# A change to a kernel

A Trainium2 kernel in Tile. Each change is traced through the code before it is run; then its result is given, and at the end why.

## The inputs

From the reference program:

~~~python
D_MODEL = 1024
BATCH = 1
SEQ = 512
DEPTH = 2
N_MIXERS = 2
N_CONV_LAYERS = (DEPTH + N_MIXERS - 1) // N_MIXERS
N_NSA_LAYERS = DEPTH // N_MIXERS
D_FF = 2816
CONV_WIDTH = 3
NSA_HEADS = 16
HEAD_DIM = D_MODEL // NSA_HEADS
NSA_GROUPS = 4
HEADS_PER_GROUP = NSA_HEADS // NSA_GROUPS
KV_DIM = NSA_GROUPS * HEAD_DIM
CMP_BLOCK = 32
CMP_STRIDE = 16
CMP_HIDDEN = 256
SEL_BLOCK = 64
SEL_TOP_N = 16
WINDOW = 512
Q_BLOCK = 128
REL_BUCKETS = 32
REL_MAX_DIST = 128
NSA_IN_DIM = NSA_HEADS * HEAD_DIM + 6 * KV_DIM + 3 * NSA_HEADS
RMS_EPS = 1e-6
NEG_INF = -1e30
FORCE = 1e9
HALF = 0.5
kernel_name = "hybrid_conv_nsa_macaron_adaln"
_drawn_inputs = setup_inputs
def setup_inputs(seed: int = 0) -> dict:
    key = jax.random.key(seed)
    ks = jax.random.split(key, 20)
    f32 = jnp.float32
    def nrm(k, shape, s):
        return jax.random.normal(k, shape, dtype=f32) * s
    return {
        "x": nrm(ks[0], (BATCH, SEQ, D_MODEL), 1.0),
        "c": nrm(ks[1], (BATCH, D_MODEL), 1.0),
        "norm_g": 1.0 + nrm(ks[2], (DEPTH, 3, D_MODEL), 0.02),
        "ada_w": nrm(ks[3], (DEPTH, D_MODEL, 9 * D_MODEL), 0.5 * D_MODEL ** -0.5),
        "ada_b": nrm(ks[4], (DEPTH, 9 * D_MODEL), 0.02),
        "ffn_w_in": nrm(ks[5], (DEPTH, 2, D_MODEL, 2 * D_FF), D_MODEL ** -0.5),
        "ffn_w_out": nrm(ks[6], (DEPTH, 2, D_FF, D_MODEL), D_FF ** -0.5),
        "conv_w_in": nrm(ks[7], (N_CONV_LAYERS, D_MODEL, 3 * D_MODEL), D_MODEL ** -0.5),
        "conv_w": nrm(ks[8], (N_CONV_LAYERS, CONV_WIDTH, D_MODEL), CONV_WIDTH ** -0.5),
        "conv_w_out": nrm(ks[9], (N_CONV_LAYERS, D_MODEL, D_MODEL), D_MODEL ** -0.5),
        "nsa_w_in": nrm(ks[10], (N_NSA_LAYERS, D_MODEL, NSA_IN_DIM), D_MODEL ** -0.5),
        "nsa_cmp_pos": nrm(ks[11], (N_NSA_LAYERS, CMP_BLOCK, HEAD_DIM), 0.5),
        "nsa_cmp_w1": nrm(ks[12], (N_NSA_LAYERS, 2, CMP_BLOCK * HEAD_DIM, CMP_HIDDEN), (CMP_BLOCK * HEAD_DIM) ** -0.5),
        "nsa_cmp_w2": nrm(ks[13], (N_NSA_LAYERS, 2, CMP_HIDDEN, HEAD_DIM), CMP_HIDDEN ** -0.5),
        "nsa_q_gain": 1.0 + nrm(ks[14], (N_NSA_LAYERS, HEAD_DIM), 0.02),
        "nsa_k_gain": 1.0 + nrm(ks[15], (N_NSA_LAYERS, 3, HEAD_DIM), 0.02),
        "nsa_w_out": nrm(ks[16], (N_NSA_LAYERS, D_MODEL, D_MODEL), D_MODEL ** -0.5),
        "rel_bias": nrm(ks[17], (REL_BUCKETS, NSA_HEADS), 0.5),
    }
def setup_inputs(seed=0):
    import zlib
    import numpy as np
    out = dict(_drawn_inputs(seed))
    spreads = {}
    factors = {'norm_g': 3.944,
     'nsa_q_gain': 62.695,
     'nsa_k_gain': 63.512,
     'rel_bias': 23.434,
     'nsa_cmp_pos': 7.433}
    for name, (base, spread) in spreads.items():
        noise = np.random.default_rng([zlib.crc32(name.encode()), seed]).standard_normal(out[name].shape)
        drawn = base * np.exp(spread * noise) if base else spread * noise
        out[name] = __import__('jax').numpy.asarray(drawn.astype(out[name].dtype))
    for name, factor in factors.items():
        out[name] = (out[name] * factor).astype(out[name].dtype)
    return out
~~~

## The kernel

This version passes the check below. Parts that the changes do not touch are left out, as marked.

~~~python
import math
from contextlib import ExitStack
import numpy as np
import concourse.bass as bass
import concourse.tile as tile
from concourse import mybir
from concourse.masks import make_identity
from concourse._compat import with_exitstack
F32 = mybir.dt.float32
F32R = mybir.dt.float32r
I32 = mybir.dt.int32
AF = mybir.ActivationFunctionType
ALU = mybir.AluOpType
AX = mybir.AxisListType
PSUM = bass.MemoryType.PSUM
DRAM = bass.MemoryType.DRAM
P = 128
D = 1024
T = 512
HT = T // 2
KD = D // P
FF = 2816
NJ = FF // P
PARTS = ((0, 8), (8, 15), (15, 22))
FOUR = ((0, 6), (6, 12), (12, 18), (18, 22))
NB = T // P
CW = 256
HD = 64
NHEAD = 16
NG = 4
NCMP = 31
NPAD = 32
TBL = 1024
NR = 16
EPS = 1e-6
MASK = 1e30
NSUB = 6
NMOD = 24
NADA = 24
FIRST = 3
GC0 = math.sqrt(2.0 / math.pi)
GC1 = 0.044715
RSQ = float(0x5F3759DF)
HALVES = ((0, HT), (HT, T))
@with_exitstack
def decoder_kernel(ctx, tc, xT, cT, ng, adaw, adab, ffi, ffo, cwi, cw, cwo,
                   nwi, nwg, pos, w1, w2, qg, kg, nwo, rb, onehot, rowok, out):
    nc = tc.nc
    def pool(es, name, bufs, **kw):
        kw.setdefault("reuse_waits", "tile")
        return es.enter_context(tc.tile_pool(name=name, bufs=bufs, **kw))
    cst = pool(ctx, "cst", 1)
    wp = pool(ctx, "wp", 4)
    tp = pool(ctx, "tp", 1)
    sp = pool(ctx, "sp", 3)
    dr = ctx.enter_context(tc.tile_pool(name="dr", bufs=1, space=DRAM))
    ps = None
    BANKS = {"mm": 6, "pr": 2, "nat": 2, "s": 2, "t": 2, "o": 2}
    def psum(name, tag="mm"):
        return ps.tile([P, T], F32, name=name, tag=tag, bufs=BANKS[tag])
    def new_psum():
        nonlocal ps
        ps_stack.pop_all().close()
        ps = pool(ps_stack, "ps", 1, space=PSUM)
    TAGS = {"t": (4, T), "sq": (2, T), "xr": (2, HT), "dg": (1, HT)}
    def tmp(name, n=T, tag="t"):
        bufs, size = TAGS[tag]
        return tp.tile([P, n], F32, name=name, tag=tag, padded_shape=[P, size], bufs=bufs)
    ada_es = ctx.enter_context(ExitStack())
    ap = ada_es.enter_context(tc.tile_pool(name="ada", bufs=4))
    cond = ap.tile([P, D], F32, name="cond", bufs=1)
    nc.sync.dma_start(cond, bass.AP(tensor=cT.tensor, offset=cT.offset, ap=[[0, P], [1, D]]))
    x = [cst.tile([P, T], F32, name=f"x{d}") for d in range(KD)]
    ngs = cst.tile([P, NSUB * KD], F32, name="ngs")
    adabs = cst.tile([P, NSUB * NMOD], F32, name="adabs")
    for d in range(KD):
        nc.sync.dma_start(x[d], xT[d])
        if d == 3:
            nc.sync.dma_start(ngs, ng)
            nc.sync.dma_start(adabs, adab)
    ident = cst.tile([P, P], F32, name="ident")
    make_identity(nc, ident)
    ones = cst.tile([P, P], F32, name="ones")
    nc.vector.memset(ones, 1.0)
    cws = cst.tile([P, 3 * KD], F32, name="cws")
    qgs = cst.tile([P, 1], F32, name="qgs")
    kgs = cst.tile([P, 3], F32, name="kgs")
    rowm = cst.tile([P, 1], F32, name="rowm")
    mods = cst.tile([P, NSUB * NMOD], F32, name="mods")
    nc.scalar.activation(cond, cond, AF.Silu)
    def mod(s, kind, d):
        c = s * NMOD + kind * KD + d
        return mods[:, c:c + 1]
    def ada_tile(ap, s, t, split=False):
        raw = ap.tile([P, D], F32, name="adaraw")
        nc.sync.dma_start(raw, adaw[s * NADA + t])
        m = mods[:, s * NMOD + t:s * NMOD + t + 1]
        if split:
            nc.gpsimd.tensor_tensor(raw, raw, cond, ALU.mult)
            nc.scalar.activation(raw, raw, AF.Copy, accum_out=m)
        else:
            nc.vector.tensor_tensor_reduce(out=raw, in0=raw, in1=cond, scale=1.0, scalar=0.0,
                                           op0=ALU.mult, op1=ALU.add, accum_out=m)
    def ada_scale(s, a, b):
        c = s * NMOD
        nc.vector.tensor_add(mods[:, c + a:c + b], mods[:, c + a:c + b], adabs[:, c + a:c + b])
        nc.vector.scalar_tensor_tensor(mods[:, c + a:c + b], mods[:, c + a:c + b], 1.0,
                                       ngs[:, s * KD + a:s * KD + b], op0=ALU.add, op1=ALU.mult)
    def ada_shift(s, a, b):
        c = s * NMOD + KD
        nc.vector.tensor_add(mods[:, c + a:c + b], mods[:, c + a:c + b], adabs[:, c + a:c + b])
    def ada_gate(s):
        c = s * NMOD + 2 * KD
        if s % 3 == 1:
            nc.vector.tensor_add(mods[:, c:c + KD], mods[:, c:c + KD], adabs[:, c:c + KD])
        else:
            nc.vector.tensor_add(mods[:, c:c + KD], mods[:, c:c + KD], adabs[:, c:c + KD])
            nc.vector.tensor_scalar(mods[:, c:c + KD], mods[:, c:c + KD], 0.5, None, op0=ALU.mult)
    def ada_first(ap, d):
        ada_tile(ap, 0, d)
        ada_tile(ap, 0, KD + d, d % 2 == 1)
        ada_scale(0, d, d + 1)
        ada_shift(0, d, d + 1)
    def ada_jobs(ap, s):
        lo = 2 * KD if s == 0 else 0
        jobs = [(lambda t=t: ada_tile(ap, s, t)) for t in range(lo, NADA)]
        def end():
            if s:
                ada_scale(s, 0, KD)
                ada_shift(s, 0, KD)
            ada_gate(s)
        return jobs + [end]
    def split(src, hi, lo):
        nc.scalar.activation(hi, src, AF.Copy)
        nc.vector.tensor_tensor(lo, src, hi, ALU.subtract)
    def mm3(o, sh, sl, mh, ml, first, last):
        nc.tensor.matmul(o, sh, mh, start=first, stop=False)
        nc.tensor.matmul(o, sh, ml, start=False, stop=False)
        nc.tensor.matmul(o, sl, mh, start=False, stop=last)
    def weights(src, nk, ncol, own=None, held=3):
        def part(name, dt, bufs):
            return (own or wp).tile([P, nk * ncol], dt, name=name, tag=name, padded_shape=[P, KD * P], bufs=bufs)
        hi, lo = part("whi", F32R, held), part("wlo", F32R, held)
        raw = part("wraw", F32, 3 if own is None else 2)
        nc.sync.dma_start(raw.rearrange("p (a n) -> p a n", a=src.shape[1]), src)
        split(raw, hi, lo)
        return [t.rearrange("p (k n) -> p k n", n=ncol) for t in (hi, lo)]
    def project(o, w, wc, h, ks, first, last, a=0, b=T):
        c = slice(wc * P, (wc + 1) * P)
        for n, (kw, k) in enumerate(ks):
            mm3(o, w[0][:, kw, c], w[1][:, kw, c], h[0][k][:, a:b], h[1][k][:, a:b],
                first and n == 0, last and n == len(ks) - 1)
    def rsqrt(v, n):
        def small(name, dt=F32):
            return sp.tile([P, n], dt, name=name, padded_shape=[P, 16], bufs=2)
# ... lines 156 to 167 left out
    class Norm:
        def __init__(self, s):
            self.s = s
            self.acc = tp.tile([P, T], F32, name="nacc", tag="nacc", bufs=1)
            self.n = [0, 0]
            self.pr = []
# ... lines 174 to 190 left out
        def finish(self, hfs):
            with tc.high_priority():
# ... lines 193 to 198 left out
                v = sp.tile([P, n], F32, name="nv", tag="nv", padded_shape=[P, NB])
# ... lines 200 to 206 left out
        def start(self):
# ... lines 208 to 216 left out
            v = sp.tile([P, NB], F32, name="nv", tag="nv", padded_shape=[P, NB])
# ... lines 218 to 225 left out
        def whole(self, d):
            sc, sh = mod(self.s, 0, d), mod(self.s, 1, d)
            xr = tmp("xr")
            nc.vector.tensor_mul(xr, x[d], self.all)
            nc.scalar.activation(self.hi[d], xr, AF.Identity, scale=sc, bias=sh)
            hf_ = tmp("hf")
            nc.scalar.activation(hf_, xr, AF.Identity, scale=sc, bias=sh)
            nc.vector.tensor_tensor(self.lo[d], hf_, self.hi[d], ALU.subtract)
        def alloc(self, hp):
            self.full = None
            self.hi = [hp.tile([P, T], F32R, name=f"hhi{d}") for d in range(KD)]
            self.lo = [hp.tile([P, T], F32R, name=f"hlo{d}") for d in range(KD)]
            return self.hi, self.lo
        def alloc_seven(self, tt, tq):
            self.full = tq.tile([P, KD, T], F32, name="hfull")
            self.t = [tq.tile([P, KD // 2, HT], F32, name=f"t{j}") for j in range(4)]
            self.th = [tt.tile([P, KD // 2, HT], F32R, name=f"th{j}") for j in range(4)]
            self.tl = [tt.tile([P, KD // 2, HT], F32R, name=f"tl{j}") for j in range(4)]
        def piece(self, d, hf):
            a, b = HALVES[hf]
            sc, sh = mod(self.s, 0, d), mod(self.s, 1, d)
# ... lines 247 to 256 left out
        def quarters(self):
            n = KD // 2
            b11, b12 = self.full[:, 0:n, 0:HT], self.full[:, 0:n, HT:T]
            b21, b22 = self.full[:, n:KD, 0:HT], self.full[:, n:KD, HT:T]
            t = self.t
            nc.vector.tensor_tensor(t[0], b11, b12, ALU.subtract)
            nc.vector.tensor_tensor(t[2], b22, b12, ALU.subtract)
            nc.vector.scalar_tensor_tensor(t[1], t[0], -1.0, b22, op0=ALU.mult, op1=ALU.subtract)
            nc.vector.scalar_tensor_tensor(t[3], t[1], -1.0, b21, op0=ALU.mult, op1=ALU.subtract)
            for j in (2, 0, 3, 1):
                split(t[j], self.th[j], self.tl[j])
            self.blocks = [(lambda i, j=j: (self.th[j][:, i, :], self.tl[j][:, i, :])) for j in range(4)]
        def quarter(self, f, t):
            a, b = HALVES[t]
            return lambda i: (self.hi[f * KD // 2 + i][:, a:b], self.lo[f * KD // 2 + i][:, a:b])
    def residual(s, d, o, nrm, a=0, b=T, late=False):
        nc.vector.scalar_tensor_tensor(x[d][:, a:b], o[:, 0:b - a], mod(s, 2, d), x[d][:, a:b], op0=ALU.mult, op1=ALU.add)
        if nrm is not None:
            nrm.square(d, a, b, late)
        elif b == T:
            nc.sync.dma_start(out[d], x[d])
    def head_start(nrm, h, jobs, both=3):
        os = [psum("hs") for _ in jobs]
        def go(n, ks, a, b):
            for k in ks:
                w, wc, kw = jobs[n](k)
                project(os[n][:, a:b], w, wc, h, [(kw, k)], k == 0, k == KD - 1, a, b)
# ... lines 284 to 298 left out
        return os
    def tail(s, nrm, jobs, h, ahead):
        nxt = ahead() if ahead else None
        for a, b in HALVES:
            for d, w, wc, ks in jobs:
                o = psum("ty")
                project(o[:, 0:b - a], w, wc, h, ks, True, True, a, b)
                residual(s, d, o, nrm, a, b, True)
        return nxt
    def spread(jobs, n):
        left, total = [n], len(jobs)
        def fill():
            left[0] -= 1
            while len(jobs) * n > total * left[0]:
                jobs.pop(0)()
        return fill
    def ffn_in(f, j, c, own=None):
        return weights(ffi[f, j, c], KD, P, own)
    def ffn_out(f, d, m, j0, j1, own=None):
        src = ffo[f, d:d + m, :, j0 * P:j1 * P].rearrange("d p c -> p d c")
        return weights(src, m * (j1 - j0), P, own)
    class Hidden:
        def __init__(self, es, bufs):
            self.fa = pool(es, "fa", bufs, side="right")
            self.hi, self.lo = [], []
        def keep(self, af):
            hi = self.fa.tile([P, T], F32R, name="ahi", tag="a")
            lo = self.fa.tile([P, T], F32R, name="alo", tag="a")
            split(af, hi, lo)
            self.hi.append(hi)
            self.lo.append(lo)
        def activate(self, g, u):
            sg = tmp("sg")
            nc.scalar.activation(sg, g, AF.Silu)
            af = tmp("af")
            nc.vector.tensor_mul(af, sg, u)
            self.keep(af)
    def pair(f, j, h, own=None):
        gu = []
        for c in range(2):
            w = ffn_in(f, j, c, own if c else None)
            o = psum("gu")
            project(o, w, 0, h, [(k, k) for k in range(KD)], True, True)
            gu.append(o)
        return gu
    def ffn_first(s, f, nrm, nxt, extra, ahead, first, soon, own):
        with ExitStack() as es:
            hp = pool(es, "hp", 1)
# ... lines 347 to 351 left out
            def fill():
                early() if soon else late()
# ... lines 354 to 383 left out
    def ffn(s, f, nrm, nxt, w0, ahead):
        with ExitStack() as es:
# ... lines 386 to 393 left out
            def seven_products(j):
                QT = KD * P // 2
                quart = lambda c, k: ffi[f, j, c].rearrange("p k n -> p (k n)")[:, k * QT:(k + 1) * QT]
                raw = wp.tile([P, 2, QT], F32, name="wraw", tag="wraw", bufs=3)
                whi = wp.tile([P, 2, QT], F32R, name="whi", tag="whi", bufs=3)
                wlo = wp.tile([P, 2, QT], F32R, name="wlo", tag="wlo", bufs=3)
                qa = swa.tile([P, 2, QT], F32, name="qa", bufs=2)
                qb = swa.tile([P, 3, QT], F32, name="qb")
                ah_, al_ = (sw.tile([P, 2, QT], F32R, name=f"qa{e}", bufs=2) for e in "hl")
                bh_, bl_ = (sw.tile([P, 3, QT], F32R, name=f"qb{e}") for e in "hl")
                e = sw.tile([P, 4, HT], F32, name="e")
# ... lines 405 to 415 left out
                def product(o, w, b):
                    for i in range(KD // 2):
                        c = slice(i * P, (i + 1) * P)
                        mh, ml = b(i)
                        mm3(o, w[0][:, c], w[1][:, c], mh, ml, i == 0, i == KD // 2 - 1)
# ... lines 421 to 479 left out
    def conv(s, nrm, nxt, extra, w0, ahead, own):
        with ExitStack() as es:
# ... lines 482 to 488 left out
            for d in range(KD):
# ... lines 490 to 500 left out
                cs = tmp("cs")
                nc.scalar.activation(cs, cg, AF.Copy)
                u = ca.tile([P, T + 2], F32, name="u")
                nc.vector.memset(u[:, 0:2], 0.0)
# ... lines 505 to 512 left out
                hi = ca.tile([P, T], F32R, name="zhi", bufs=KD)
                lo = ca.tile([P, T], F32R, name="zlo", bufs=KD)
                split(z, hi, lo)
                zh.append(hi)
                zl.append(lo)
                fill()
            z = (zh, zl)
            h_es.close()
            tw = pool(es, "tw", 1)
            for d in range(KD - 3):
                w = weights(cwo[d], KD, P)
                o = psum("y")
                project(o, w, 0, z, ks, True, True)
                residual(s, d, o, nxt)
                fill()
            assert not extra
            return tail(s, nxt, [(d, weights(cwo[d], KD, P, tw), 0, ks) for d in range(KD - 3, KD)], z, ahead)
    tbl = dr.tile([2, P, TBL], F32, name="tbl")
    def bias_table():
        with tc.tile_pool(name="bt", bufs=1) as bt:
            oh = bt.tile([33, TBL], F32, name="oh")
            nc.sync.dma_start(oh, onehot)
            rbs = bt.tile([32, 16], F32, name="rbs")
            nc.sync.dma_start(rbs, rb)
            rbn = bt.tile([33, 16, NR], F32, name="rbn")
            nc.vector.memset(rbn, MASK)
            nc.vector.tensor_scalar(rbn[0:32], rbs[:, :, None].to_broadcast([32, 16, NR]), -1.0, None, op0=ALU.mult)
            rbf = rbn.rearrange("p h r -> p (h r)")
            for A in range(2):
                ts = bt.tile([P, TBL], F32, name="ts")
                for c in range(2):
                    o = psum("pt")
                    nc.tensor.matmul(o, rbf[:, A * P:(A + 1) * P], oh[:, c * T:(c + 1) * T], start=True, stop=True)
                    nc.scalar.activation(ts[:, c * T:(c + 1) * T], o, AF.Copy)
                nc.sync.dma_start(tbl[A], ts)
    def nsa_in(c, own=None):
        return [weights(nwi[c, kh], KD // 2, CW, own if kh else None) for kh in range(2)]
    def nsa(s, nrm, nxt, w0, ahead):
        with ExitStack() as es:
            na = pool(es, "na", 1, side="right")
            hpool = es.enter_context(ExitStack())
            hp = pool(hpool, "hp", 1)
            h = nrm.alloc(hp)
            kn = [[na.tile([P, 2, CW], F32, name=f"kn{b}{hf}") for hf in range(2)] for b in range(2)]
            vn = [[na.tile([P, NG, 2, HD], F32R, name=f"vn{b}{t}") for t in range(NB)] for b in range(2)]
            kch = na.tile([P, P], F32R, name="kch")
            kcl = na.tile([P, P], F32R, name="kcl")
            vcc = na.tile([P, 2, HD], F32R, name="vcc")
            gsb = na.tile([P, NB, 48], F32, name="gsb")
            qn = [None] * NG
            def natural(c, each):
                w = nsa_in(c, nw)
                def half(hf):
                    o = psum("nat", "nat")
                    for t in range(2):
                        tk = slice((2 * hf + t) * P, (2 * hf + t + 1) * P)
                        oc = o[:, t * CW:(t + 1) * CW]
                        for k in range(KD):
                            wh, wl = w[k // 4]
                            mm3(oc, h[0][k][:, tk], h[1][k][:, tk], wh[:, k % 4, :], wl[:, k % 4, :],
                                k == 0, k == KD - 1)
                    each(hf, o)
                return [lambda: half(0), lambda: half(1)]
            def normed(dst):
                def each(hf, o):
                    sq = tmp("sq", tag="sq")
                    nc.scalar.activation(sq, o, AF.Square)
                    v = sp.tile([P, 8], F32, name="vq")
                    nc.vector.tensor_reduce(v, sq.rearrange("p (a b) -> p a b", b=HD), axis=AX.X, op=ALU.add)
                    nc.vector.tensor_scalar(v, v, 1.0 / HD, EPS, op0=ALU.mult, op1=ALU.add)
                    r = rsqrt(v, 8)
                    nc.vector.tensor_tensor(dst[hf].rearrange("p t (a b) -> p (t a) b", b=HD),
                                            o.rearrange("p (a b) -> p a b", b=HD),
                                            r[:, :, None].to_broadcast([P, 8, HD]), ALU.mult)
                return each
            def values(dst):
                def each(hf, o):
                    for t in range(2):
                        src = o[:, t * CW:(t + 1) * CW].rearrange("p (g e) -> p g e", e=HD)
                        d = dst[2 * hf + t]
                        split(src, d[:, :, 0, :], d[:, :, 1, :])
                return each
            def queries(g):
                qn[g] = [na.tile([P, 2, CW], F32, name=f"qn{g}{hf}", tag="qn", bufs=3) for hf in range(2)]
                return natural(g, normed(qn[g]))
            def query_steps(g):
                w = []
                for kh in range(2):
                    w.append(weights(nwi[g, kh], KD // 2, CW))
                    yield
                qn[g] = [na.tile([P, 2, CW], F32, name=f"qn{g}{hf}", tag="qn", bufs=3) for hf in range(2)]
                for hf in range(2):
                    o = psum("nat", "nat")
                    for t in range(2):
                        tk = slice((2 * hf + t) * P, (2 * hf + t + 1) * P)
                        oc = o[:, t * CW:(t + 1) * CW]
                        for k in range(KD):
                            wh, wl = w[k // 4]
                            mm3(oc, h[0][k][:, tk], h[1][k][:, tk], wh[:, k % 4, :], wl[:, k % 4, :],
                                k == 0, k == KD - 1)
                            if k % 4 == 3:
                                yield
                    normed(qn[g])(hf, o)
                yield
            def run(jobs):
                for j in jobs:
                    j()
            with ExitStack() as es2:
                nw = pool(es2, "nw", 1)
                compress, wv = compressor(es2, nrm, h, w0, kch, kcl, vcc, gsb)
                new_psum()
                run(queries(0))
                run(natural(8, normed(kn[0])))
                compress(0)
                run(natural(6, normed(kn[1])))
                run(natural(7, values(vn[1])))
                compress(1)
                run(natural(9, values(vn[0])))
                gates(es2, h, gsb)
            return attend(es, s, nxt, ahead, qn, kn, vn, kch, kcl, vcc, gsb, query_steps, hpool)
    def compressor(es, nrm, h, wk, kch, kcl, vcc, gsb):
            cm = pool(es, "cm", 1)
            wv = nsa_in(5)
            os = head_start(nrm, h, [(lambda k, w=w, A=A: (w[k // 4], A, k % 4)) for w in (wk, wv) for A in range(2)], 2)
            poss = cm.tile([P, 16], F32, name="poss")
            nc.sync.dma_start(poss, pos)
            flh = cm.tile([P, 16, P], F32R, name="flh")
            fll = cm.tile([P, 16, P], F32R, name="fll")
            nc.gpsimd.memset(flh.bitcast(F32), 0.0)
            nc.gpsimd.memset(fll.bitcast(F32), 0.0)
            fhv = flh.rearrange("p i (g n) -> p i g n", g=NG)
            flv = fll.rearrange("p i (g n) -> p i g n", g=NG)
            t2s = []
            for kv in range(2):
                t2 = cm.tile([P, NG, T // 2], F32, name=f"t2{kv}")
                for A in range(2):
                    o = os[2 * kv + A]
                    for g in range(2):
                        ov = o[g * HD:(g + 1) * HD].rearrange("d (m p) -> d p m", p=2)
                        for e in range(2):
                            nc.scalar.activation(t2[e * HD:(e + 1) * HD, 2 * A + g, :], ov[:, e, :], AF.Copy)
                t2s.append(t2)
            def compress(kv):
                t2 = t2s[kv]
                for i in range(16):
                    src = t2[:, :, i:i + 8 * (NCMP - 1) + 1:8]
                    nc.scalar.activation(fhv[:, i, :, 0:NCMP], src, AF.Identity, bias=poss[:, i:i + 1])
                    nc.vector.scalar_tensor_tensor(flv[:, i, :, 0:NCMP], src, poss[:, i:i + 1], fhv[:, i, :, 0:NCMP],
                                                   op0=ALU.add, op1=ALU.subtract)
                ph = psum("ph", "nat")
                for c in range(4):
                    w = weights(w1[kv, c], KD // 2, CW)
                    for k in range(4):
                        i = c * 4 + k
                        mm3(ph[:, 0:CW], flh[:, i, :], fll[:, i, :], w[0][:, k, :], w[1][:, k, :], i == 0, i == 15)
                z = cm.tile([P, CW], F32, name="z")
                nc.vector.tensor_copy(z, ph[:, 0:CW])
                z3 = cm.tile([P, CW], F32, name="z3")
                nc.vector.tensor_mul(z3, z, z)
                nc.vector.tensor_scalar(z3, z3, GC1, 1.0, op0=ALU.mult, op1=ALU.add)
                nc.vector.tensor_mul(z3, z3, z)
                th = cm.tile([P, CW], F32, name="th")
                nc.scalar.activation(th, z3, AF.Tanh, scale=GC0)
                nc.vector.tensor_scalar(z, z, 0.5, None, op0=ALU.mult)
                hid = cm.tile([P, CW], F32, name="hid")
                nc.vector.scalar_tensor_tensor(hid, th, 1.0, z, op0=ALU.add, op1=ALU.mult)
                pht = psum("pht", "t")
                for c in range(2):
                    nc.tensor.transpose(pht[:, c * P:(c + 1) * P], hid[:, c * P:(c + 1) * P], ident)
                hT = cm.tile([P, 2, P], F32, name="hT")
                nc.vector.tensor_copy(hT.rearrange("p a b -> p (a b)"), pht[:, 0:2 * P])
                w2s = cm.tile([P, 2, HD], F32, name="w2s")
                nc.sync.dma_start(w2s, w2[kv])
                po = psum("po", "t")
                for c in range(2):
                    nc.tensor.matmul(po[:, 0:HD], hT[:, c, :], w2s[:, c, :], start=(c == 0), stop=(c == 1))
                if kv == 0:
                    ksq = cm.tile([P, HD], F32, name="ksq")
                    kss = cm.tile([P, 1], F32, name="kss")
                    nc.scalar.activation(ksq, po[:, 0:HD], AF.Square, accum_out=kss)
                    v = cm.tile([P, 1], F32, name="kv_")
                    nc.vector.tensor_scalar(v, kss, 1.0 / HD, EPS, op0=ALU.mult, op1=ALU.add)
                    r = rsqrt(v, 1)
                    kd = cm.tile([P, 2, HD], F32, name="kd")
                    for c in range(2):
                        nc.vector.tensor_scalar(kd[:, c, :], po[:, 0:HD], r, None, op0=ALU.mult)
                    pk = psum("pk", "t")
                    nc.tensor.transpose(pk[:, 0:P], kd.rearrange("p a b -> p (a b)"), ident)
                    nc.scalar.activation(kch, pk[:, 0:P], AF.Copy, scale=kgs[:, 2:3])
                    nc.vector.scalar_tensor_tensor(kcl, pk[:, 0:P], kgs[:, 2:3], kch, op0=ALU.mult, op1=ALU.subtract)
                else:
                    split(po[:, 0:HD], vcc[:, 0, :], vcc[:, 1, :])
            return compress, wv
    def gates(es, h, gsb):
            cm = pool(es, "gm", 1)
            o = psum("gl", "nat")
            w = weights(nwg, KD, P)
            project(o, w, 0, h, [(k, k) for k in range(KD)], True, True)
            e = cm.tile([48, T], F32, name="gle")
            nc.scalar.activation(e, o[0:48], AF.Exp, scale=-1.0)
            pg = psum("pg", "t")
            for t in range(NB):
                nc.tensor.transpose(pg[:, t * 48:(t + 1) * 48], e[:, t * P:(t + 1) * P], ident[0:48, 0:48])
            ge = cm.tile([P, NB * 48], F32, name="ge")
            nc.vector.tensor_scalar(ge, pg[:, 0:NB * 48], 1.0, None, op0=ALU.add)
            nc.vector.reciprocal(gsb.rearrange("p a b -> p (a b)"), ge)
    LOFF = {3: 0, 2: 512, 0: 896, 1: 1024}
    def attend(nsa_es, s, nxt, ahead, qn, kn, vn, kch, kcl, vcc, gsb, query_steps, hpool):
        oh, ol = [], []
        ow = pool(nsa_es, "ow", 4, side="right")
        units = [(g, q, b) for g in range(NG) for q in range(NG) for b in range(2)]
        with ExitStack() as es:
            at = pool(es, "at", 1)
            lc = at.tile([P, NB, NG, NPAD], F32, name="lc")
            nc.gpsimd.memset(lc, MASK)
            tb = at.tile([P, NG, T], F32, name="tb")
            K = [[at.tile([P, T], F32R, name=f"k{b}{e}") for e in range(2)] for b in range(2)]
            Q = [at.tile([P, T], F32R, name=f"q{q}") for q in range(NG)]
            pcs = at.tile([P, NB, NG, NPAD], F32, name="pcs")
            vz = at.tile([P, NG, P], F32R, name="vz")
            nc.gpsimd.memset(vz.bitcast(F32), 0.0)
            def turned(o, srcs, cols):
                for t in range(NB):
                    nc.tensor.transpose(o[:, t * P:(t + 1) * P], srcs[t // 2][:, t % 2, cols], ident)
            def table(g, q):
                n = g * NG + q
                for e in range(P // NR):
                    src = bass.AP(tensor=tbl.tensor, offset=tbl.offset + n * NR * TBL + P - 1 - NR * e,
                                  ap=[[TBL - 1, NR], [1, T]])
                    nc.sync.dma_start(tb[NR * e:NR * (e + 1), q, :], src)
            def keys(g, b):
                o = psum("pk", "nat")
                turned(o[0:HD], kn[b], slice(g * HD, (g + 1) * HD))
                hi, lo = K[b]
                gain = kgs[0:HD, b:b + 1]
                nc.scalar.activation(hi[0:HD], o[0:HD], AF.Copy, scale=gain)
                nc.scalar.activation(hi[HD:P], o[0:HD], AF.Copy, scale=gain)
                nc.vector.scalar_tensor_tensor(lo[0:HD], o[0:HD], gain, hi[0:HD], op0=ALU.mult, op1=ALU.subtract)
                nc.gpsimd.tensor_copy(lo[HD:P], lo[0:HD])
            def heads(g, pr):
                o = psum("pq", "nat")
                turned(o, qn[g], slice(pr * P, (pr + 1) * P))
                halves = [(Q[2 * pr + e], slice(e * HD, (e + 1) * HD), slice((1 - e) * HD, (2 - e) * HD)) for e in range(2)]
                for qt, mine, other in halves:
                    nc.scalar.activation(qt[mine], o[mine], AF.Copy, scale=qgs[mine])
                for qt, mine, other in halves:
                    nc.vector.scalar_tensor_tensor(qt[other], o[mine], qgs[mine], qt[mine],
                                                   op0=ALU.mult, op1=ALU.subtract)
            pch = at.tile([P, T], F32R, name="pch")
            pcl = at.tile([P, T], F32R, name="pcl")
            fl = lambda a: a.rearrange("p i q n -> p (i q) n")
            def compressed(g):
                pc = psum("pc", "nat")
                gc = slice(g * NPAD, (g + 1) * NPAD)
                for i in range(NB):
                    for q in range(NG):
                        oc = pc[:, (i * NG + q) * NPAD:(i * NG + q + 1) * NPAD]
                        for n, m in enumerate((kch, kcl)):
                            nc.tensor.matmul(oc, Q[q][:, i * P:(i + 1) * P], m[:, gc], start=(n == 0), stop=(n == 1))
                    if i == 1:
                        yield
                pv = pc.rearrange("p (i q n) -> p i q n", i=NB, q=NG)
                for i in range(NB):
                    nb, c0 = 8 * i + 7, 415 - 128 * i
                    nc.vector.tensor_tensor(lc[:, i, :, 0:nb], pv[:, i, :, 0:nb],
                                            tb[:, :, c0:c0 + 16 * (nb - 1) + 1:16], ALU.add)
                mc = sp.tile([P, 16], F32, name="mc", bufs=2)
                nc.vector.tensor_reduce(mc, fl(lc), axis=AX.X, op=ALU.min)
                nc.vector.tensor_tensor(fl(pcs), fl(lc), mc[:, :, None].to_broadcast([P, 16, NPAD]), ALU.subtract)
                nc.scalar.activation(pcs, pcs, AF.Exp, scale=-1.0)
                yield
                sc = sp.tile([P, 16], F32, name="sc", bufs=2)
                nc.vector.tensor_reduce(sc, fl(pcs)[:, :, 0:NCMP], axis=AX.X, op=ALU.add)
                fc = sp.tile([P, NB, NG], F32, name="fc", bufs=2)
# ... lines 787 to 802 left out
            def logits(u, c):
                g, q, b = units[u]
                if c == 0:
                    Ls[u] = at.tile([P, 1280], F32, name="L", bufs=3)
                    sts[u] = sp.tile([P, 2 * NB], F32, name="st")
# ... lines 808 to 816 left out
            def smallest(u, c, sps):
                g, q, b = units[u]
                off = 0
                for i in ((3,), (2, 0), (1,))[c]:
                    n = (i + 1) * P
                    nc.vector.tensor_tensor_reduce(out=Ls[u][:, LOFF[i]:LOFF[i] + n], in0=sps[:, off:off + n],
                                                   in1=tb[:, q, T - n:T], scale=1.0, scalar=3e38,
                                                   op0=ALU.add, op1=ALU.min, accum_out=sts[u][:, i:i + 1])
                    off += n
            def exponentials(u, c):
                st = sts[u]
                for i in ((3,), (2, 0), (1,))[c]:
                    l = Ls[u][:, LOFF[i]:LOFF[i] + (i + 1) * P]
                    nc.scalar.activation(l, l, AF.Exp, bias=st[:, i:i + 1], scale=-1.0,
                                         accum_out=st[:, NB + i:NB + i + 1])
            def scaled(u):
                g, q, b = units[u]
                r = sp.tile([P, NB], F32, name="r")
                nc.vector.reciprocal(r, sts[u][:, NB:2 * NB])
                f = sp.tile([P, NB], F32, name="f")
                nc.gpsimd.tensor_tensor(f, r, gsb[:, :, (g * 4 + q) * 3 + 2 - b], ALU.mult)
                for i in range(NB):
                    l = Ls[u][:, LOFF[i]:LOFF[i] + (i + 1) * P]
                    nc.gpsimd.tensor_scalar(l, l, f[:, i:i + 1], 0.0, op0=ALU.mult, op1=ALU.add)
            def turn(u, c):
# ... lines 842 to 849 left out
                hi = at.tile([P, off], F32R, name=f"pth{c}")
                lo = at.tile([P, off], F32R, name=f"ptl{c}")
                nc.scalar.activation(hi, pt[:, 0:off], AF.Copy)
                pts[u, c] = hi, lo, segs
                return lambda: nc.vector.tensor_tensor(lo, pt[:, 0:off], hi, ALU.subtract)
            def apply(u, c):
                g, q, b = units[u]
                hi, lo, segs = pts.pop((u, c))
                if b == 0 and c == 0:
                    os[g, q] = psum("o", "o")
                o = os[g, q]
                for j, cc in segs:
                    n = T - j * P
                    v = vn[b][j][:, g].rearrange("p a e -> p (a e)")
                    nc.tensor.matmul(o[:, j * P:T], v, hi[:, cc:cc + n], start=(b == 0 and j == 0), stop=False)
                    nc.tensor.matmul(o[:, j * P:T], v, lo[:, cc:cc + n], start=False, stop=False)
            def finish(u):
                g, q, b = units[u]
                if b == 0:
                    return
                o = os.pop((g, q))
                nc.tensor.matmul(o, vz[:, q, :], pch, start=False, stop=False)
                nc.tensor.matmul(o, vz[:, q, :], pcl, start=False, stop=True)
                e = q % 2
                if e == 0:
                    os["sum"] = at.tile([P, T], F32, name="osum")
                osum = os["sum"]
                mine, other = slice(e * HD, (e + 1) * HD), slice((1 - e) * HD, (2 - e) * HD)
                nc.scalar.activation(osum[mine], o[other], AF.Copy)
                nc.vector.tensor_tensor(osum[mine], o[mine], osum[mine], ALU.add)
                if e == 1:
                    hi, lo = [(tp if g % 2 else ow).tile([P, T], F32R, name=n, tag="t", bufs=4) for n in ("ohi", "olo")]
                    split(osum, hi, lo)
                    oh.append(hi)
                    ol.append(lo)
            def out_steps(g):
                for c in range(2):
                    w = weights(nwo[g, c], 2, T)
                    yield
                    for dd in range(4):
                        d = 4 * c + dd
                        y = psum("y", "nat")
                        project(y, w, dd, (oh, ol), [(k, 2 * g + k) for k in range(2)], True, True)
                        yield
                        yt = tmp("yt", tag="sq")
                        nc.scalar.activation(yt, y, AF.Copy, scale=mod(s, 2, d))
                        nc.gpsimd.tensor_tensor(x[d], x[d], yt, ALU.add)
            LEAD, N = 3, len(units)
            START = -LEAD - 2
            needed = {v: [] for v in range(START, N)}
            tables = {v: [] for v in range(START, N)}
            for g in range(NG):
                v0 = 8 * g
                c = compressed(g)
                for q in range(NG):
                    tables[max(v0 - 9 + 2 * q, START)].append((g, q))
                needed[v0 - 5].append(lambda g=g: heads(g, 0))
                needed[v0 - 4].append(lambda g=g: keys(g, 0))
                needed[v0 - 3].append(lambda g=g: keys(g, 1))
                needed[v0 - 2].append(lambda g=g: heads(g, 1))
                for v in (v0 - 2, v0 - 1, v0 - 1, v0):
                    needed[v].append(lambda c=c: next(c))
            shares = [(query_steps(1), START, 3), (query_steps(2), 3, 9), (out_steps(0), 9, 14),
                      (query_steps(3), 14, 19), (out_steps(1), 19, 27)]
            def share(v):
                for steps, v0, v1 in shares:
                    if v0 <= v < v1:
                        n = 11
                        return steps, n * (v - v0 + 1) // (v1 - v0) - n * (v - v0) // (v1 - v0), v == v1 - 1
                return None, 0, False
            for v in range(START, N):
                a, b, u = v + LEAD, v + 1, v
                steps, n, end = share(v)
                todo = needed[v] + [lambda: next(steps, None)] * n
                def fill(left):
                    for _ in range(-(-len(todo) // left)):
                        todo.pop(0)()
# ... lines 927 to 946 left out
                if end:
                    for _ in steps:
                        pass
        hpool.close()
        new_psum()
        with ExitStack() as es:
            tw = pool(es, "tw", 1)
            w = [[weights(nwo[g, c], 2, T, tw, 4) for c in range(2)] for g in (2, 3)]
            w0 = ahead()
            for a, b in HALVES:
                for d in range(KD):
                    o = psum("ty")
                    for k in range(4):
                        project(o[:, 0:b - a], w[k // 2][d // 4], d % 4, (oh, ol), [(k % 2, 4 + k)], k == 0, k == 3, a, b)
                    residual(s, d, o, nxt, a, b, True)
        return w0
    ps_stack = ctx.enter_context(ExitStack())
    new_psum()
    nrm = Norm(0)
    nrm.start()
    todo = [j for s in range(NSUB) for j in ada_jobs(ap, s)]
    def upto(s, n=0):
        m = len(todo) - (NSUB - s) * (NADA + 1) + n
        part, todo[:] = todo[:m], todo[m:]
        return part
    def small():
        nc.sync.dma_start(cws, cw)
        nc.sync.dma_start(qgs, qg)
        nc.sync.dma_start(kgs, kg)
        nc.sync.dma_start(rowm, rowok)
        nc.vector.tensor_scalar(qgs, qgs, -0.125, None, op0=ALU.mult)
        bias_table()
    def ffn_ahead(f):
        return lambda: [ffn_in(f, j, c) for j, c in ((0, 0), (0, 1), (1, 0))]
    nxt = Norm(1)
    soon = upto(1)
    w = ffn_first(0, 0, nrm, nxt, [small] + upto(2, NADA // 2), lambda: [weights(cwi[c], KD, P) for c in range(3)],
                  lambda d: ada_first(ap, d), soon, ap)
    nrm, nxt = nxt, Norm(2)
    w = conv(1, nrm, nxt, upto(6), w, ffn_ahead(1), ap)
    ada_es.close()
    nrm, nxt = nxt, Norm(3)
    w = ffn(2, 1, nrm, nxt, w, ffn_ahead(2))
    nrm, nxt = nxt, Norm(4)
    w = ffn(3, 2, nrm, nxt, w, lambda: nsa_in(4))
    nrm, nxt = nxt, Norm(5)
    w = nsa(4, nrm, nxt, w, ffn_ahead(3))
    ffn(5, 3, nxt, None, w, None)
def _tiles(w, kt, cols):
    k, n = w.shape
    kc = k // (kt * P)
    return w.reshape(kc, kt, P, n // cols, cols).transpose(3, 0, 2, 1, 4)
def _buckets():
    m = np.arange(TBL)
    dist = 511 - m
    n = np.maximum(dist, 0)
    nf = np.maximum(n, 1).astype(np.float32)
    large = 16 + (np.log(nf / np.float32(16)) / np.float32(math.log(8.0)) * np.float32(16)).astype(np.int32)
    large = np.minimum(large, 31)
    b = np.where(n < 16, n, large)
    oh = np.zeros((33, TBL), np.float32)
    oh[b, m] = 1.0
    oh[32, dist < 0] = 1.0
    return oh
def _layout(v):
# ... lines 1012 to 1029 left out
    r["nwi"] = _tiles(wi[:, :D + 6 * 256], 4, CW)
# ... lines 1031 to 1036 left out
    r["qg"] = np.tile(a["nsa_q_gain"][0], 2)[:, None]
    kg = a["nsa_k_gain"][0]
    r["kg"] = np.stack([np.tile(kg[i], 2) for i in (2, 1, 0)], axis=1)
    r["nwo"] = _tiles(a["nsa_w_out"][0], 2, T).transpose(1, 0, 2, 3, 4)
# ... lines 1041 to 1044 left out
def kernel(**inputs):
# ... lines 1046 to 1049 left out
    for name, a in _layout(inputs).items():
        arrays[f"in_{name}"] = a
        args[name] = nc.dram_tensor(f"in_{name}", a.shape, mybir.dt.from_np(a.dtype), kind="ExternalInput").ap()
    args["out"] = nc.dram_tensor("out_0", [KD, P, T], F32, kind="ExternalOutput").ap()
# ... lines 1054 to 1059 left out
~~~

## The check

Each version is built for the chip and then run in the instruction-level simulator with its race detector on. The run must end, and the outputs must be finite and agree with the reference within bounds. A version can fail by a data race, a semaphore race, a deadlock, NaN or inf, wrong values, a read of memory that it has not written, or a refusal by the build. The simulator fills memory that was never written with NaN and refuses most reads of bytes that still belong to an earlier tile. Tile gives a tile its slot at its first write; tiles of one tag take their slots in the order in which the code first writes them, while other ready work may be reordered; a deadlock over slots is found when the kernel is built. The race detector takes semaphore waits and drains, with what follows from them, as order. Queue order serves between TensorE's matmuls and transposes, except in the row-tile case below; on another engine it does not order a compute instruction's write after an earlier compute instruction's read, whatever the distance. It also counts as data races, when nothing orders them, two engines on one PSUM bank and 32-partition quadrant, reads included; two matmuls from different row tiles of one tiling mode into one bank and quadrant; and two Pool instructions in which different Q7 cores both read or both write the same 16 partitions, the cores being counted from each operand's start partition. A wait on an engine's compute instruction covers its earlier compute instructions. Most reads of SBUF or PSUM bytes last written under another tensor's name are refused, padding included.

## Change 1, to the kernel above

~~~diff
--- before.py
+++ after.py
@@ -55,7 +55,7 @@
     sp = pool(ctx, "sp", 3)
     dr = ctx.enter_context(tc.tile_pool(name="dr", bufs=1, space=DRAM))
     ps = None
-    BANKS = {"mm": 6, "pr": 2, "nat": 2, "s": 2, "t": 2, "o": 2}
+    BANKS = {"mm": 6, "pr": 2, "pre": 5, "pt": 3, "nat": 2, "s": 2, "t": 2, "o": 2}
     def psum(name, tag="mm"):
         return ps.tile([P, T], F32, name=name, tag=tag, bufs=BANKS[tag])
     def new_psum():
@@ -563,7 +563,7 @@
             def natural(c, each):
                 w = nsa_in(c, nw)
                 def half(hf):
-                    o = psum("nat", "nat")
+                    o = psum("nat", "pre")
                     for t in range(2):
                         tk = slice((2 * hf + t) * P, (2 * hf + t + 1) * P)
                         oc = o[:, t * CW:(t + 1) * CW]
@@ -571,7 +571,8 @@
                             wh, wl = w[k // 4]
                             mm3(oc, h[0][k][:, tk], h[1][k][:, tk], wh[:, k % 4, :], wl[:, k % 4, :],
                                 k == 0, k == KD - 1)
-                    each(hf, o)
+                    with tc.high_priority():
+                        each(hf, o)
                 return [lambda: half(0), lambda: half(1)]
             def normed(dst):
                 def each(hf, o):
@@ -595,12 +596,12 @@
             def queries(g):
                 qn[g] = [na.tile([P, 2, CW], F32, name=f"qn{g}{hf}", tag="qn", bufs=3) for hf in range(2)]
                 return natural(g, normed(qn[g]))
-            def query_steps(g):
+            def steps(c, begin):
                 w = []
                 for kh in range(2):
-                    w.append(weights(nwi[g, kh], KD // 2, CW))
+                    w.append(weights(nwi[c, kh], KD // 2, CW))
                     yield
-                qn[g] = [na.tile([P, 2, CW], F32, name=f"qn{g}{hf}", tag="qn", bufs=3) for hf in range(2)]
+                each = begin()
                 for hf in range(2):
                     o = psum("nat", "nat")
                     for t in range(2):
@@ -612,8 +613,15 @@
                                 k == 0, k == KD - 1)
                             if k % 4 == 3:
                                 yield
-                    normed(qn[g])(hf, o)
+                    each(hf, o)
                 yield
+            def query_steps(g):
+                def begin():
+                    qn[g] = [na.tile([P, 2, CW], F32, name=f"qn{g}{hf}", tag="qn", bufs=3) for hf in range(2)]
+                    return normed(qn[g])
+                return steps(g, begin)
+            def value_steps():
+                return steps(9, lambda: values(vn[0]))
             def run(jobs):
                 for j in jobs:
                     j()
@@ -621,15 +629,27 @@
                 nw = pool(es2, "nw", 1)
                 compress, wv = compressor(es2, nrm, h, w0, kch, kcl, vcc, gsb)
                 new_psum()
-                run(queries(0))
-                run(natural(8, normed(kn[0])))
-                compress(0)
-                run(natural(6, normed(kn[1])))
-                run(natural(7, values(vn[1])))
-                compress(1)
-                run(natural(9, values(vn[0])))
-                gates(es2, h, gsb)
-            return attend(es, s, nxt, ahead, qn, kn, vn, kch, kcl, vcc, gsb, query_steps, hpool)
+                c0, c1 = compress(0), compress(1)
+                next(c0)
+                q0, k0, k1, v1 = queries(0), natural(8, normed(kn[0])), natural(6, normed(kn[1])), natural(7, values(vn[1]))
+                run(q0)
+                run(k0[:1])
+                next(c0)
+                next(c1)
+                run(k0[1:])
+                run(k1[:1])
+                next(c0)
+                next(c1)
+                run(k1[1:])
+                g = gates(es2, h, gsb)
+                next(g)
+                next(c0, None)
+                run(v1[:1])
+                next(c1, None)
+                next(g, None)
+                run(v1[1:])
+            new_psum()
+            return attend(es, s, nxt, ahead, qn, kn, vn, kch, kcl, vcc, gsb, query_steps, value_steps, hpool)
     def compressor(es, nrm, h, wk, kch, kcl, vcc, gsb):
             cm = pool(es, "cm", 1)
             wv = nsa_in(5)
@@ -654,12 +674,15 @@
                 t2s.append(t2)
             def compress(kv):
                 t2 = t2s[kv]
-                for i in range(16):
-                    src = t2[:, :, i:i + 8 * (NCMP - 1) + 1:8]
-                    nc.scalar.activation(fhv[:, i, :, 0:NCMP], src, AF.Identity, bias=poss[:, i:i + 1])
-                    nc.vector.scalar_tensor_tensor(flv[:, i, :, 0:NCMP], src, poss[:, i:i + 1], fhv[:, i, :, 0:NCMP],
-                                                   op0=ALU.add, op1=ALU.subtract)
-                ph = psum("ph", "nat")
+                for e in range(2):
+                    i = slice(8 * e, 8 * e + 8)
+                    src = bass.AP(tensor=t2.tensor, offset=t2.offset + 8 * e, ap=[t2.ap[0], [1, 8], [T // 2, NG], [8, NCMP]])
+                    raw = cm.tile([P, 8, NG, NCMP], F32, name="flr")
+                    nc.vector.tensor_tensor(raw, src, poss[:, i, None, None].to_broadcast([P, 8, NG, NCMP]), ALU.add)
+                    nc.scalar.activation(fhv[:, i, :, 0:NCMP], raw, AF.Copy)
+                    nc.vector.tensor_tensor(flv[:, i, :, 0:NCMP], raw, fhv[:, i, :, 0:NCMP], ALU.subtract)
+                yield
+                ph = psum("ph", "pre")
                 for c in range(4):
                     w = weights(w1[kv, c], KD // 2, CW)
                     for k in range(4):
@@ -676,14 +699,15 @@
                 nc.vector.tensor_scalar(z, z, 0.5, None, op0=ALU.mult)
                 hid = cm.tile([P, CW], F32, name="hid")
                 nc.vector.scalar_tensor_tensor(hid, th, 1.0, z, op0=ALU.add, op1=ALU.mult)
-                pht = psum("pht", "t")
+                yield
+                pht = psum("pht", "pt")
                 for c in range(2):
                     nc.tensor.transpose(pht[:, c * P:(c + 1) * P], hid[:, c * P:(c + 1) * P], ident)
                 hT = cm.tile([P, 2, P], F32, name="hT")
                 nc.vector.tensor_copy(hT.rearrange("p a b -> p (a b)"), pht[:, 0:2 * P])
                 w2s = cm.tile([P, 2, HD], F32, name="w2s")
                 nc.sync.dma_start(w2s, w2[kv])
-                po = psum("po", "t")
+                po = psum("po", "pt")
                 for c in range(2):
                     nc.tensor.matmul(po[:, 0:HD], hT[:, c, :], w2s[:, c, :], start=(c == 0), stop=(c == 1))
                 if kv == 0:
@@ -696,7 +720,8 @@
                     kd = cm.tile([P, 2, HD], F32, name="kd")
                     for c in range(2):
                         nc.vector.tensor_scalar(kd[:, c, :], po[:, 0:HD], r, None, op0=ALU.mult)
-                    pk = psum("pk", "t")
+                    yield
+                    pk = psum("pk", "pt")
                     nc.tensor.transpose(pk[:, 0:P], kd.rearrange("p a b -> p (a b)"), ident)
                     nc.scalar.activation(kch, pk[:, 0:P], AF.Copy, scale=kgs[:, 2:3])
                     nc.vector.scalar_tensor_tensor(kcl, pk[:, 0:P], kgs[:, 2:3], kch, op0=ALU.mult, op1=ALU.subtract)
@@ -705,19 +730,20 @@
             return compress, wv
     def gates(es, h, gsb):
             cm = pool(es, "gm", 1)
-            o = psum("gl", "nat")
+            o = psum("gl", "pre")
             w = weights(nwg, KD, P)
             project(o, w, 0, h, [(k, k) for k in range(KD)], True, True)
             e = cm.tile([48, T], F32, name="gle")
             nc.scalar.activation(e, o[0:48], AF.Exp, scale=-1.0)
-            pg = psum("pg", "t")
+            yield
+            pg = psum("pg", "pt")
             for t in range(NB):
                 nc.tensor.transpose(pg[:, t * 48:(t + 1) * 48], e[:, t * P:(t + 1) * P], ident[0:48, 0:48])
             ge = cm.tile([P, NB * 48], F32, name="ge")
             nc.vector.tensor_scalar(ge, pg[:, 0:NB * 48], 1.0, None, op0=ALU.add)
             nc.vector.reciprocal(gsb.rearrange("p a b -> p (a b)"), ge)
     LOFF = {3: 0, 2: 512, 0: 896, 1: 1024}
-    def attend(nsa_es, s, nxt, ahead, qn, kn, vn, kch, kcl, vcc, gsb, query_steps, hpool):
+    def attend(nsa_es, s, nxt, ahead, qn, kn, vn, kch, kcl, vcc, gsb, query_steps, value_steps, hpool):
         oh, ol = [], []
         ow = pool(nsa_es, "ow", 4, side="right")
         units = [(g, q, b) for g in range(NG) for q in range(NG) for b in range(2)]
@@ -909,7 +935,7 @@
                 needed[v0 - 2].append(lambda g=g: heads(g, 1))
                 for v in (v0 - 2, v0 - 1, v0 - 1, v0):
                     needed[v].append(lambda c=c: next(c))
-            shares = [(query_steps(1), START, 3), (query_steps(2), 3, 9), (out_steps(0), 9, 14),
+            shares = [(value_steps(), START, START + 2), (query_steps(1), START + 2, 3), (query_steps(2), 3, 9), (out_steps(0), 9, 14),
                       (query_steps(3), 14, 19), (out_steps(1), 19, 27)]
             def share(v):
                 for steps, v0, v1 in shares:
@@ -951,7 +977,14 @@
         new_psum()
         with ExitStack() as es:
             tw = pool(es, "tw", 1)
-            w = [[weights(nwo[g, c], 2, T, tw, 4) for c in range(2)] for g in (2, 3)]
+            srcs = [nwo[g, c] for c in range(2) for g in (2, 3)]
+            raw = [tw.tile([P, 2, T], F32, name=f"er{i}") for i in range(4)]
+            hl = [[tw.tile([P, 2, T], F32R, name=f"e{e}{i}") for e in "hl"] for i in range(4)]
+            for i in range(4):
+                nc.sync.dma_start(raw[i], srcs[i])
+            for i in range(4):
+                split(raw[i], *hl[i])
+            w = [[hl[2 * c + g] for c in range(2)] for g in range(2)]
             w0 = ahead()
             for a, b in HALVES:
                 for d in range(KD):
~~~

### Trace

1. The hunks in order.
- `BANKS` gains tags "pre" (5 banks) and "pt" (3 banks).
- `natural`: `o` moves from tag "nat" to "pre"; `each` runs under `tc.high_priority()`.
- `query_steps` becomes `steps(c, begin)`; `value_steps` computes chunk 9 into `vn[0]` with tag "nat".
- The `es2` body is reordered: `compress` and `gates` become generators; `queries(0)` and three `natural(...)` calls are made on one line before any `run`; a second `new_psum()` follows.
- `compress`: a hand-built AP on `t2`, a new tile "flr" in `cm` (bufs 1), writes to the shared `flh`/`fll`; `ph` to "pre"; `pht`, `po`, `pk` to "pt"; yields.
- `gates`: "pre", "pt", one yield.
- `attend`: `shares` starts with `value_steps()` over v = -5, -4.
- Final block: `tw` tiles `er*`, `eh*`, `el*` replace `weights(..., tw, 4)`.

2. PSUM banks. After the first `new_psum()` the `es2` block uses "pre" and "pt" only: 5 + 3 = 8 banks. The added `new_psum()` closes that pool before `attend` uses "nat", "o" and probably "s" and "t": 2 each, 8 in all. Both phases fit.

3. The new source AP. `t2` is `[P, NG, 256]`, so the group step is `T // 2` = 256. The element offset is 8e + i' + 256g + 8n. The old slice gave i + 8n inside group g with i = 8e + i', which is the same. The largest offset is 8 + 7 + 768 + 240 = 1023, inside the 1024-element row. Dim 0 is `t2.ap[0]`, and no later step is a whole row. `raw` is `[P, 8, 4, 31]` fp32, 3968 bytes per partition. Both inputs of each `tensor_tensor` start at partition 0. Column 31 of `flh`/`fll` keeps the memset zeros. The values match the old formula.

4. What `natural` does at call time. Its first line, `w = nsa_in(c, nw)`, runs when `natural` is called, not when the returned lambdas run. `nsa_in` calls `weights(nwi[c, kh], KD // 2, CW, own if kh else None)` for kh = 0 and 1, and each call traces a DMA and a `split` at once. kh = 0 goes to `wp` and kh = 1 goes to `nw`. In both pools the tags "whi" and "wlo" have `held=3` slots. The line `q0, k0, k1, v1 = queries(0), natural(8, ...), natural(6, ...), natural(7, ...)` therefore first-writes "whi" tiles in this order:
- `wp`: Wq0, Wk0, Wk1, Wv1
- `nw`: Nq0, Nk0, Nk1, Nv1

That makes four tiles on three slots per tag. The fourth write waits for a release.

5. Is four on three a deadlock by itself? Wv1 needs a slot of Wq0, Wk0 or Wk1. Wq0's readers are the `mm3` calls of `run(q0)`, which need `h`, Wq0, Nq0 and "pre" banks. None of these waits on Wv1. Ready work may be reordered, so the scheduler can place the q0 matmuls before Wv1's split. After both q0 halves, Wq0 and Nq0 are released, and Wv1 and Nv1 take those slots. In `nw` no further tile follows, so that pool closes cleanly.

6. Continuing the `wp` "whi" order. After `run(q0)` and `run(k0[:1])`, the second `next(c0)` resumes at `ph = psum("ph", "pre")` and calls `weights(w1[kv, c], KD // 2, CW)` four times with no `own`, so in `wp`. The order is Wq0, Wk0, Wk1, Wv1, C0a, C0b, C0c, C0d, and later C1a to C1d and the gate weights. When C0a needs a slot, Wv1 has already been written, and the three slots hold Wk0, Wk1 and Wv1. One of them must be released. Each is read by both halves of its chunk, since `wh, wl = w[k // 4]` sits inside `half(hf)`. Wk0 is released only after k0 half 1, Wk1 after k1 half 1, and Wv1 after v1 half 1.

7. Can k0 half 1 run before C0a? Its PSUM tile is `psum("nat", "pre")`, and `ph` is now in the same tag. The code writes the "pre" tiles in this order:
- q0h0, q0h1, k0h0
- ph(c0)
- k0h1, k1h0
- ph(c1)
- k1h1, gl, v1h0, v1h1

Tiles of one tag are first written in code order, so k0h1's first matmul comes after the first write of ph(c0). That write is `mm3(ph[:, 0:CW], flh[:, i, :], fll[:, i, :], w[0][:, k, :], ...)` at i = 0, which reads C0a. The five banks give no way round this, because the constraint is the order of first writes and not the number of banks.

8. The cycle. ph(c0)'s first matmul needs C0a's hi. C0a's split needs a "whi" slot in `wp`. The slots hold Wk0, Wk1 and Wv1. Their releases need k0h1, k1h1 or v1h1 respectively, and all three are "pre" tiles first written after ph(c0). Can C0a slip in before Wv1 and take Wq0's slot? No: Wv1 precedes C0a in the "whi" write order. Every release waits on ph(c0), and ph(c0) waits on a release. In the passing code each `natural` was run to its end before the next call, so no held weight had readers behind `ph`. Any earlier "whi" tiles (`w0`, `wv`) are read in `head_start`, whose lines are partly left out; they could only add pressure on the slots.

9. Shared `flh`/`fll`. The first `next(c1)` follows the second `next(c0)`, which traces all 16 `mm3` reads of kv = 0. The kv = 1 writes come after them as write-after-read on the same tiles, and Tile tracks that with semaphores.

10. One-slot tiles in `cm`. hid(c0) is read by the `pht` transposes in the third `next(c0)`, traced before the second `next(c1)` writes hid(c1). kd(c0) is written in the third call and read in `next(c0, None)`, and kv = 1 makes no `kd`. c0 has three yields and gets four calls; c1 has two yields and gets three calls. Both run to the end.

11. "pt" order: pht0, po0, pg does not come yet, then pk, pht1, po1, pg. po0's readers finish before the yield, so three banks suffice.

12. `value_steps`. `steps` yields 2 + 2·2·2 + 1 = 11 times, matching `n = 11`; v = -5 takes 5 and v = -4 takes 6. `vn[0]` is fully traced by v = -4. The position of `apply(0, ·)` lies in left-out lines.

13. Final weights. `srcs[2c + (g-2)]` and `w[g'][c] = hl[2c + g']` give `w[k // 2][d // 4]` = group 2 + k//2, chunk c, shaped `[P, 2, T]` as `project` indexes it. The space is 12 tiles of 4 KiB = 48 KiB, against (4 + 4 + 2) × 4 = 40 KiB before. The total cannot be formed from the printed lines.

14. Weighing. Steps 6 to 8 give a slot cycle that holds on every schedule under the tag-order rule, and it arises in the `es2` block; the effect of the 8 KiB growth in `tw` is only possible. The forecast is a deadlock over the `wp` "whi" slots and the "pre" order, reported when the kernel is built.

Verdict before the run: it deadlocks (chance of passing: 7 in 100).

### Result

The version deadlocked.

~~~text
DeadlockException: Deadlock detected!
Tile w2s_13374 (needed by I-13375, InstDMACopy from kernel.py::709) is waiting for a slot of tag 'w2s' (without tag= or offset=, a tile's tag is its name) of pool 'cm' (bufs=1); all of that tag's slots are held by w2s_13080.
Tile flr_12917 (needed by I-12918, InstTensorTensor from kernel.py::681) is waiting for a slot of tag 'flr' (without tag= or offset=, a tile's tag is its name) of pool 'cm' (bufs=1); all of that tag's slots are held by flr_12913.
Tile whi_12830 (needed by I-12834, InstActivation from kernel.py::134) is waiting for a slot of tag 'whi' (without tag= or offset=, a tile's tag is its name) of pool 'wp' (bufs=3); all of that tag's slots are held by whi_12562, whi_12574, whi_12586.
Tile wraw_12886 (needed by I-12887, InstDMACopy from kernel.py::145) is waiting for a slot of tag 'wraw' (without tag= or offset=, a tile's tag is its name) of pool 'wp' (bufs=3); all of that tag's slots are held by wraw_12832, wraw_12850, wraw_12868.
If the tiles on a line above must be live at the same time, raise bufs= for their tag or give some of them another tag.
  line 1087, in kernel: with tile.TileContext(nc) as tc:
~~~

## Trying a fix

Steps 4 to 8 found it: `whi_12830`, first of the `ph` weights of kv = 0, waits in `wp` (bufs=3) on `whi_12562`, `whi_12574` and `whi_12586`, loaded ahead for k0, k1 and v1. The other waits follow. A repair must load each chunk just before its first half.

~~~diff
--- before.py
+++ after.py
@@ -632,10 +632,11 @@
                 c0, c1 = compress(0), compress(1)
                 next(c0)
-                q0, k0, k1, v1 = queries(0), natural(8, normed(kn[0])), natural(6, normed(kn[1])), natural(7, values(vn[1]))
-                run(q0)
+                run(queries(0))
+                k0 = natural(8, normed(kn[0]))
                 run(k0[:1])
                 next(c0)
                 next(c1)
                 run(k0[1:])
+                k1 = natural(6, normed(kn[1]))
                 run(k1[:1])
                 next(c0)
@@ -645,4 +646,5 @@
                 next(g)
                 next(c0, None)
+                v1 = natural(7, values(vn[1]))
                 run(v1[:1])
                 next(c1, None)
~~~

At each `ph` only one chunk, k0 or k1, still holds a `wp` slot per tag; the four compression weights rotate through the other two, and their readers are traced before the next load. The interleaving and the bank tags stay. The printed `es2` tiles, `flr` and `gm` included, add up to about 205 KiB before `sp` and left-out tiles, close to the usable 208 KiB. That space, and the left-out place of `apply`, are the remaining risks. Chance of passing: 77 in 100.

The patched version passed the check.

The patched version passes the build, the simulator and the race detector; it was not run on a chip. It cures the slot cycle and keeps the interleaving. It gives up the early place in the code of the loads of k0, k1 and v1. "A repair must load each chunk just before its first half" is too strong: loading k0 before `run(queries(0))` would also leave only k0 held at kv = 0's `ph`. The sum of about 205 KiB covers printed tiles only. The left-out tiles cannot be counted here, and that the whole fits is shown by the pass.

## Why change 1 failed

The deciding rule is Tile's, given with the check: tiles of one tag are first written in code order, so a later "pre" tile cannot overtake `ph`, however many banks are free. Before the change `natural` also loaded weights at call time, but the `run(natural(...))` lines finished both halves before the next call, so no held weight had a reader behind `ph`.

On a chip. The build stops while the instructions are being ordered, so no program exists and nothing reaches a chip.

The trace in hindsight. The forecast was right, and steps 6 to 8 decided it. Step 7's "`ph` is now in the same tag" misleads: `ph` and `natural`'s `o` were both in "nat" before the change, and what is new is the interleaving of the halves with `ph`. The patched version keeps the 8 KiB growth in `tw`, so it fits. Step 2 guessed "s" and "t" from left-out lines; step 12 left `apply` open, and the pass settles it for the check.

To carry over. When a change interleaves stages and hoists calls that load weights at call time, list the tiles of each tag in first-write order, count how many stay held at each new allocation against `bufs`, and check whether their last readers sit behind the waiting work, through the data it makes or through the first-write order of any tag that they share, as the PSUM tag "pre" here.
